# A change to a kernel

A Trainium2 kernel in Tile for eight cores. Each change is traced through the code before it is run; then its result is given, and at the end why.

## The inputs

From the reference program:

~~~python
D_MODEL = 1024
BATCH = 1
SEQ = 1024
DEPTH = 2
GRID_W = 64
N_MIXERS = 2
NA_HEADS = 16
NA_HEAD_DIM = D_MODEL // NA_HEADS
NA_KH = 8
NA_KW = 16
DA_HEADS = 8
DA_HEAD_DIM = D_MODEL // (2 * DA_HEADS)
Q_BLOCK = 128
T5_BUCKETS = 32
T5_MAX_DIST = 128
D_FF = 2816
CONV_WIDTH = 3
PLE_DIM = 256
N_NORMS = 5
N_A_LAYERS = (DEPTH + 1) // 2
N_B_LAYERS = DEPTH // 2
EPS = 1e-6
kernel_name = "hybrid_natten_diffattn_convglu_encoder"
_drawn_inputs = setup_float32
def setup_float32(seed: int = 0) -> dict:
    key = jax.random.key(0)
    ks = jax.random.split(key, 20)
    f32 = jnp.float32
    D, F = D_MODEL, D_FF
    nrm = lambda k, s: jax.random.normal(k, s, f32)
    return {
        'x': nrm(ks[0], (BATCH, SEQ, D)),
        'p': nrm(ks[1], (DEPTH, BATCH, SEQ, PLE_DIM)),
        'norm_g': 1.0 + 0.05 * nrm(ks[2], (DEPTH, N_NORMS, D)),
        'na_w_qkv': nrm(ks[3], (N_A_LAYERS, D, 3 * D)) * D ** -0.5,
        'na_rpb': 0.1 * nrm(ks[4], (N_A_LAYERS, NA_HEADS, 2 * NA_KH - 1, 2 * NA_KW - 1)),
        'na_w_o': nrm(ks[5], (N_A_LAYERS, D, D)) * D ** -0.5,
        'da_w_qkv': nrm(ks[6], (N_B_LAYERS, D, 3 * D)) * D ** -0.5,
        'da_lambda': 0.1 * nrm(ks[7], (N_B_LAYERS, 4, DA_HEAD_DIM)),
        'da_subln_g': 1.0 + 0.05 * nrm(ks[8], (N_B_LAYERS, 2 * DA_HEAD_DIM)),
        'da_w_o': nrm(ks[9], (N_B_LAYERS, D, D)) * D ** -0.5,
        't5_table': 0.1 * nrm(ks[10], (T5_BUCKETS, DA_HEADS)),
        'ffn_w_in': nrm(ks[11], (DEPTH, D, 2 * F)) * D ** -0.5,
        'ffn_conv_w': nrm(ks[12], (DEPTH, CONV_WIDTH, F)) * CONV_WIDTH ** -0.5,
        'ffn_conv_b': 0.02 * nrm(ks[13], (DEPTH, F)),
        'ffn_w_out': nrm(ks[14], (DEPTH, F, D)) * F ** -0.5,
        'ple_w_gate': nrm(ks[15], (DEPTH, D, D)) * D ** -0.5,
        'ple_w_proj': nrm(ks[16], (DEPTH, PLE_DIM, D)) * PLE_DIM ** -0.5,
    }
def setup_float32(seed=0):
    import zlib
    import numpy as np
    out = dict(_drawn_inputs(seed))
    spreads = {}
    factors = {'t5_table': 3.679, 'ffn_conv_b': 3.834}
    for name, (base, spread) in spreads.items():
        noise = np.random.default_rng([zlib.crc32(name.encode()), seed]).standard_normal(out[name].shape)
        drawn = base * np.exp(spread * noise) if base else spread * noise
        out[name] = __import__('jax').numpy.asarray(drawn.astype(out[name].dtype))
    for name, factor in factors.items():
        out[name] = (out[name] * factor).astype(out[name].dtype)
    return out
def setup_inputs():
    return {k: jnp.asarray(v).astype(jnp.bfloat16) for k, v in setup_float32(0).items()}
~~~

## The kernel

This version passes the check below. Parts that the changes do not touch are left out, as marked.

~~~python
# ... lines 1 to 12 stand in the diff
T5_RUNS = [(-1023, 15), (-90, 14), (-63, 13), (-45, 12), (-31, 11), (-22, 10), (-15, 9), (-11, 8), (-7, 7),
           (-6, 6), (-5, 5), (-4, 4), (-3, 3), (-2, 2), (-1, 1), (0, 0), (1, 17), (2, 18), (3, 19), (4, 20),
           (5, 21), (6, 22), (7, 23), (8, 24), (12, 25), (16, 26), (23, 27), (32, 28), (46, 29), (64, 30), (91, 31)]
def input_shard_spec():
    c8 = ("core_a", "core_b", "hbm")
    return {
# ... lines 19 to 24 stand in the diff
    return np.asarray(a, dtype=np.float32).astype(ml_dtypes.bfloat16)
def _onehot():
    oh = np.zeros((32, 2048), np.float32)
    ends = [r for r, _ in T5_RUNS[1:]] + [1024]
    for (s, b), e in zip(T5_RUNS, ends):
        oh[b, s + 1023:e + 1023] = 1.0
    return oh
def _mask():
    qc = 63 - np.arange(64)
    cs = np.clip(qc - 8, 0, 48)
    kc = np.arange(64)
    ok = (kc[None] >= cs[:, None]) & (kc[None] < cs[:, None] + 16)
    m = np.where(ok, 0.0, NEG).astype(np.float32)
    return np.concatenate([m, m], 0)
# ... lines 39 to 44 stand in the diff
    flip_d = nc.inline_tensor(_np_bf16(np.eye(128)[::-1]), name="c_flip")
    onehot_d = nc.inline_tensor(_np_bf16(_onehot()), name="c_onehot")
    mask_d = nc.inline_tensor(_np_bf16(_mask()), name="c_mask")
    rpb_s = nc.dram_tensor("rpb_s", [30, 192], BF)
    t5_s = nc.dram_tensor("t5_s", [1, 2304], BF)
# ... lines 50 to 56 stand in the diff
        st = es.enter_context(tc.sbuf_pool(name="stat", bufs=4))
        xall = b16.tile([128, 8, 1024], BF, name="xall", tag="b16")
# ... lines 59 to 110 stand in the diff
            for q in range(4):
                t = wp.tile([128, 2, 1024], BF, name="wff", tag="wff")
# ... lines 113 to 148 stand in the diff
            r = st.tile([128, w], F32, name="rs", tag=f"rs{w}")
            nc.gpsimd.tensor_tensor(out=r[:], in0=ms[:], in1=neghalf[:, 0:w], op=A.pow)
            return r
        prmT = []
        def make_prm(l, ps):
            pt = ps.tile([128, 128], BF, name="tr", tag="tr")
            nc.tensor.transpose(pt[:], prm[l][:], ident[:])
            t = cp.tile([128, 128], F32, name=f"prmT{l}")
            nc.vector.tensor_copy(t[:], pt[:])
            prmT.append(t)
        def gcol(l, n, k):
            return prmT[l][:, 88 + n * 8 + k:88 + n * 8 + k + 1]
        QT = ap_.tile([128, 1024], BF, name="QT", tag="QT")
        KT = ap_.tile([128, 1024], BF, name="KT", tag="KT")
        V = ap_.tile([128, 8, 128], BF, name="V", tag="V")
        hT = b16.tile([128, 8, 1024], BF, name="hT", tag="b16")
        osend = ap_.tile([128, 8, 128], BF, name="osend0", tag="osend")
        with tc.psum_pool(name="psA", bufs=2) as ps:
            make_prm(0, ps)
            for half in range(2):
# ... lines 169 to 175 stand in the diff
                        nc.vector.tensor_tensor_reduce(out=jk[:], in0=xall[:, t, :], in1=xall[:, t, :], scale=1.0,
# ... lines 177 to 182 stand in the diff
                    nc.vector.tensor_scalar(out=h[:], in0=xall[:, half * 4 + t4, :], scalar1=r[:, t4:t4 + 1],
                                            scalar2=None, op0=A.mult)
                    hs.append(h)
                for k in range(8):
                    pt = ps.tile([128, 512], BF, name="tr", tag="tr")
                    for t4 in range(4):
                        nc.tensor.transpose(pt[:, t4 * 128:(t4 + 1) * 128], hs[t4][:, k * 128:(k + 1) * 128], ident[:])
                    dst = hT[:, k, half * 512:(half + 1) * 512]
                    if k % 2 == 0:
                        nc.scalar.activation(dst, pt[:], AF.Copy, scale=gcol(0, 0, k))
                    else:
                        nc.vector.tensor_scalar(out=dst, in0=pt[:], scalar1=gcol(0, 0, k), scalar2=None, op0=A.mult)
                sl = slice(half * 512, (half + 1) * 512)
                pq = ps.tile([128, 512], F32, name="pq", tag="pq")
                pk = ps.tile([128, 512], F32, name="pk", tag="pk")
                pv = ps.tile([128, 4, 128], F32, name="pv", tag="pv")
                for k in range(8):
                    nc.tensor.matmul(pk[:], lhsT=wqkv0[:, k, 1, :], rhs=hT[:, k, sl], start=(k == 0), stop=(k == 7))
                for k in range(8):
                    nc.tensor.matmul(pq[:], lhsT=wqkv0[:, k, 0, :], rhs=hT[:, k, sl], start=(k == 0), stop=(k == 7))
                nc.vector.tensor_copy(KT[:, sl], pk[:])
                nc.scalar.activation(QT[:, sl].rearrange("p (c j) -> p c j", j=128),
                                     pq[:].rearrange("p (c j) -> p c j", j=128)[:, :, ::-1], AF.Copy, scale=0.125)
                for t4 in range(4):
                    t = half * 4 + t4
                    for k in range(8):
                        nc.tensor.matmul(pv[:, t4, :], lhsT=hT[:, k, t * 128:(t + 1) * 128], rhs=wqkv0[:, k, 2, :],
                                         start=(k == 0), stop=(k == 7))
                nc.vector.tensor_copy(V[:, half * 4:half * 4 + 4, :], pv[:])
        with tc.psum_pool(name="psB", bufs=2, reuse_waits="tile") as ps:
            for c in range(8):
                if c < 2:
                    r0, nr, joff = 0, 8, 6 - 2 * c
                elif c >= 6:
                    r0, nr, joff = 8, 8, 8 - 2 * c + 6
                else:
                    r0, nr, joff = 2 * c - 4, 9, None
                nk = nr * 64
                k0 = r0 * 64
                po = ps.tile([128, 128], F32, name="po", tag="po", bufs=1)
                rr = st.tile([128, 2], F32, name="rr", tag="rr")
                sS = []
                for h in range(2):
                    S = ps.tile([128, 576], F32, name="S", tag="S")
                    sS.append(S)
                for n0 in range(0, nk, 512):
                    n1 = min(nk, n0 + 512)
                    for h in range(2):
# ... lines 231 to 237 stand in the diff
                                                   in1=bias.rearrange("p r c -> p (r c)"), scale=-1.0, scalar=3.0e38,
                                                   op0=A.add, op1=A.min, accum_out=nm[:])
                    E = wk.tile([128, 576], BF, name="E", tag="E")
                    sm = st.tile([128, 1], F32, name="sm", tag="sm")
                    nc.scalar.activation(E[:, 0:nk], sb[:, 0:nk], AF.Exp, bias=nm[:], scale=-1.0, accum_out=sm[:])
                    nc.vector.reciprocal(out=rr[:, h:h + 1], in_=sm[:])
                    pt = ps.tile([128, 640], BF, name="pt", tag="pt")
                    PT = wk.tile([128, 5, 128], BF, name="PT", tag="PT")
                    nfull = nk // 128
                    for j in range(nfull):
                        nc.tensor.transpose(pt[:, j * 128:(j + 1) * 128], E[:, j * 128:(j + 1) * 128], ident[:])
                    if nk % 128:
                        nc.tensor.transpose(pt[0:64, 512:640], E[:, 512:576], ident[:])
                    eng = nc.vector if (c + h) % 2 == 0 else nc.scalar
                    cpy = nc.vector.tensor_copy if (c + h) % 2 == 0 else nc.scalar.copy
# ... lines 253 to 257 left out
                                         rhs=V[:, k0 // 128 + j, h * 64:(h + 1) * 64], start=(j == 0),
                                         stop=(j == nfull - 1 and nk % 128 == 0))
                    if nk % 128:
                        nc.tensor.matmul(po[:, h * 64:(h + 1) * 64], lhsT=PT[0:64, 4, :],
                                         rhs=V[0:64, k0 // 128 + 4, h * 64:(h + 1) * 64], start=False, stop=True)
                o = wk.tile([128, 128], BF, name="o", tag="o")
                for h in range(2):
                    nc.vector.tensor_scalar(out=o[:, h * 64:(h + 1) * 64], in0=po[:, h * 64:(h + 1) * 64],
                                            scalar1=rr[:, h:h + 1], scalar2=None, op0=A.mult)
# ... lines 267 to 279 stand in the diff
            for n in range(2):
                s = slice(n * 512, (n + 1) * 512)
                jk = wk.tile([128, 512], BF, name="jk2", tag="jk2")
                nc.scalar.activation(jk[:], psy[n][:], AF.Square, accum_out=ss[:, n:n + 1])
                nc.vector.tensor_tensor(out=tmp[:, s], in0=psy[n][:], in1=g[:, s], op=A.mult)
            tot = st.tile([128, 1], F32, name="tot", tag="tot")
            nc.vector.tensor_tensor(out=tot[:], in0=ss[:, 0:1], in1=ss[:, 1:2], op=A.add)
            r = rstd_of(tot[:], D)
            ss2 = st.tile([128, 2], F32, name="ssn2", tag="ssn2")
            for n in range(2):
                s = slice(n * 512, (n + 1) * 512)
                nc.vector.scalar_tensor_tensor(out=outt[:, s], in0=tmp[:, s], scalar=r[:], in1=res[:, s],
                                               op0=A.mult, op1=A.add)
                jk = wk.tile([128, 512], BF, name="jk2", tag="jk2")
                nc.scalar.activation(jk[:], outt[:, s], AF.Square, accum_out=ss2[:, n:n + 1])
            tot2 = st.tile([128, 1], F32, name="tot", tag="tot")
            nc.vector.tensor_tensor(out=tot2[:], in0=ss2[:, 0:1], in1=ss2[:, 1:2], op=A.add)
            return rstd_of(tot2[:], D)
        def norm_T(xt, r, l, n, dst, ps):
            h = wk.tile([128, 1024], BF, name="hn", tag="h", bufs=4)
            nc.vector.tensor_scalar(out=h[:], in0=xt[:], scalar1=r[:], scalar2=None, op0=A.mult)
            for k in range(8):
                pt = ps.tile([128, 128], BF, name="tr", tag="tr")
                nc.tensor.transpose(pt[:], h[:, k * 128:(k + 1) * 128], ident[:])
                if k % 2 == 0:
                    nc.scalar.activation(dst(k), pt[:], AF.Copy, scale=gcol(l, n, k))
                else:
                    nc.vector.tensor_scalar(out=dst(k), in0=pt[:], scalar1=gcol(l, n, k), scalar2=None, op0=A.mult)
        def ppart(l, W, ps):
            pT = wk.tile([128, 2, 128], BF, name="pT", tag="pT")
            for k in range(2):
                pt = ps.tile([128, 128], BF, name="tr", tag="tr")
                nc.tensor.transpose(pt[:], W["p"][:, k * 128:(k + 1) * 128], ident[:])
                nc.vector.tensor_copy(pT[:, k, :], pt[:])
            pp = ap_.tile([128, 1024], BF, name="pp", tag="pp")
            for n in range(2):
                y = ps.tile([128, 512], F32, name="y", tag="y")
                for k in range(2):
                    nc.tensor.matmul(y[:], lhsT=pT[:, k, :], rhs=W["proj"][:, k, n * 512:(n + 1) * 512],
# ... lines 319 to 398 stand in the diff
                    s = slice(n * 512, (n + 1) * 512)
                    y = ps.tile([128, 512], F32, name="y", tag="y")
# ... lines 401 to 432 stand in the diff
                nc.vector.tensor_tensor_reduce(out=lj[:], in0=lam[:, 2 * i, :], in1=lam[:, 2 * i + 1, :], scale=1.0,
                                               scalar=0.0, op0=A.mult, op1=A.add, accum_out=sl_[:, i:i + 1])
            el = st.tile([128, 2], F32, name="el", tag="el")
# ... lines 436 to 449 stand in the diff
        osend1 = ap_.tile([128, 8, 128], BF, name="osend1", tag="osend")
# ... lines 451 to 464 stand in the diff
            pv = [ps.tile([128, 4, 128], F32, name=f"pv{i}") for i in range(2)]
            def mov(k, half):
                return xg[:, k // 2, 4 * half:4 * half + 4, (k % 2) * 128:(k % 2) * 128 + 128]
            for k in range(8):
                for j, dst in ((1, pk), (0, pq)):
                    for half in range(2):
                        nc.tensor.matmul(dst[half][:], lhsT=wqkv1[:, k, j, :], rhs=mov(k, half), start=(k == 0),
                                         stop=(k == 7))
            for half in range(2):
                s = slice(half * 512, (half + 1) * 512)
                nc.vector.tensor_copy(KT1[:, s], pk[half][:])
                nc.scalar.activation(QT1[:, s].rearrange("p (c j) -> p c j", j=128),
                                     pq[half][:].rearrange("p (c j) -> p c j", j=128)[:, :, ::-1], AF.Copy,
                                     scale=0.125)
            for t in range(8):
                for k in range(8):
                    nc.tensor.matmul(pv[t // 4][:, t % 4, :],
                                     lhsT=xg[:, k // 2, t, (k % 2) * 128:(k % 2) * 128 + 128],
                                     rhs=wqkv1[:, k, 2, :], start=(k == 0), stop=(k == 7))
            for half in range(2):
                nc.scalar.copy(V1[:, 4 * half:4 * half + 4, :], pv[half][:])
        with tc.psum_pool(name="psI", bufs=1, reuse_waits="tile") as ps:
            for i in range(8):
                E, dg = [], []
                Ss = [ps.tile([128, 1024], F32, name="S", tag="S", bufs=2) for _ in range(2)]
# ... lines 490 to 494 left out
                for m in range(2):
                    sb = wk.tile([128, 1024], F32, name="sb1", tag="sb1")
                    nm = st.tile([128, 1], F32, name="nm", tag="nm")
                    nc.vector.tensor_tensor_reduce(out=sb[:], in0=Ss[m][:], in1=TT[:, 896 - 128 * i:1920 - 128 * i],
                                                   scale=-1.0, scalar=3.0e38, op0=A.add, op1=A.min, accum_out=nm[:])
                    e = wk.tile([128, 1024], BF, name="e", tag="h", bufs=4)
                    sm = st.tile([128, 1], F32, name="sm", tag="sm")
                    nc.scalar.activation(e[:], sb[:], AF.Exp, bias=nm[:], scale=-1.0, accum_out=sm[:])
                    r = st.tile([128, 1], F32, name="r", tag="r")
                    nc.vector.reciprocal(out=r[:], in_=sm[:])
                    if m == 1:
                        nc.vector.tensor_tensor(out=r[:], in0=r[:], in1=lamn[:], op=A.mult)
                    d = wk.tile([128, 128], BF, name="d", tag="d", bufs=4)
                    nc.vector.tensor_scalar(out=d[:], in0=flip[:], scalar1=r[:], scalar2=None, op0=A.mult)
                    E.append(e)
                    dg.append(d)
# ... lines 511 to 515 left out
                wT = wk.tile([128, 8, 128], BF, name="wT", tag="wT")
                nc.scalar.copy(wT[:], pw[:])
                po = ps.tile([128, 128], F32, name="po", tag="po")
                for j in range(8):
                    nc.tensor.matmul(po[:], lhsT=wT[:, j, :], rhs=V1[:, j, :], start=(j == 0), stop=(j == 7))
                jk = wk.tile([128, 128], F32, name="jk3", tag="jk3")
                ss = st.tile([128, 1], F32, name="ss1", tag="ss1")
                nc.scalar.activation(jk[:], po[:], AF.Square, accum_out=ss[:])
                r = rstd_of(ss[:], 128)
                o = wk.tile([128, 128], BF, name="o", tag="o")
                nc.vector.tensor_scalar(out=o[:], in0=po[:], scalar1=r[:], scalar2=None, op0=A.mult)
# ... lines 527 to 533 stand in the diff
            inc = cc.remote_dma_broadcast_einops(fin[:], xf[:], remote_sem=recv, repeat="R p f -> S p R f")
            cc.wait_inc(recv, inc, acquire=[fin[:]])
        nc.sync.dma_start(out=out[0].rearrange("(r p) f -> p r f", p=128), in_=fin[:])
~~~

## The check

Each version is built for the chip and then run in the instruction-level simulator with its race detector on. The run must end, and the outputs must be finite and agree with the reference within bounds. A version can fail by a data race, a semaphore race, a deadlock, NaN or inf, wrong values, a read of memory that it has not written, or a refusal by the build. The simulator fills memory that was never written with NaN and refuses most reads of bytes that still belong to an earlier tile. Tile gives a tile its slot at its first write; tiles of one tag take their slots in the order in which the code first writes them, while other ready work may be reordered; a deadlock over slots is found when the kernel is built.

## Change 1, to the kernel above

~~~diff
--- before.py
+++ after.py
@@ -1,12 +1,13 @@
 import numpy as np
 from concourse import bass, mybir
+from concourse.libnrt import PhysicalAddress, get_dma_mask_from_physical
 BF = mybir.dt.bfloat16
 F32 = mybir.dt.float32
 A = mybir.AluOpType
 AF = mybir.ActivationFunctionType
 GROUP = [list(range(8))]
 D = 1024
-NCH = 22
+NCH = 11
 EPS = 1e-6
 LAMBDA_INIT = 0.8 - 0.6 * float(np.exp(-0.3))
 NEG = -1.0e30
@@ -19,6 +20,9 @@
         "p": (None, None, c8, None),
         "na_rpb": (None, c8, None, None),
         "t5_table": (None, c8),
+        "ffn_conv_w": (None, None, "hbm"),
+        "ffn_conv_b": (None, "hbm"),
+        "ffn_w_out": (None, "hbm", None),
     }
 def _np_bf16(a):
     import ml_dtypes
@@ -39,6 +43,8 @@
 def kernel(tc, ins, outs):
     nc = tc.nc
     pid = nc.partition_id()
+    par = pid % 2
+    mate = (pid // 2) * 2 + 1 - par
     out = outs[0]
     x_d = ins["x"]
     identity_d = nc.inline_tensor(_np_bf16(np.eye(128)), name="c_ident")
@@ -50,7 +56,7 @@
     from contextlib import ExitStack
     with ExitStack() as es:
         cp = es.enter_context(tc.sbuf_pool(name="const", bufs=1))
-        wp = es.enter_context(tc.sbuf_pool(name="wff", bufs=15))
+        wp = es.enter_context(tc.sbuf_pool(name="wff", bufs=16))
         b16 = es.enter_context(tc.sbuf_pool(name="b16", bufs=2))
         ap_ = es.enter_context(tc.sbuf_pool(name="act", bufs=1))
         wk = es.enter_context(tc.sbuf_pool(name="work", bufs=2))
@@ -59,52 +65,59 @@
         wqkv0 = cp.tile([128, 8, 3, 128], BF, name="wqkv0")
         wqkv1 = cp.tile([128, 8, 3, 128], BF, name="wqkv1")
         ident = cp.tile([128, 128], BF, name="ident")
-        nc.scalar.dma_start(out=ident[:], in_=identity_d[:, :])
         flip = cp.tile([128, 128], BF, name="flip")
-        nc.scalar.dma_start(out=flip[:], in_=flip_d[:, :])
         prm = [cp.tile([128, 128], BF, name=f"prm{l}") for l in range(2)]
         def load_prm(l, eng):
-            eng.dma_start(out=prm[l][0:66, :], in_=ins["ffn_conv_w"][l].rearrange("t (j p) -> (t j) p", p=128))
-            eng.dma_start(out=prm[l][66:88, :], in_=ins["ffn_conv_b"][l].rearrange("(j p) -> j p", p=128))
             eng.dma_start(out=prm[l][88:128, :], in_=ins["norm_g"][l].rearrange("n (k p) -> (n k) p", p=128))
-        load_prm(0, nc.scalar)
+            eng.dma_start(out=prm[l][0:33, :], in_=ins["ffn_conv_w"][l].rearrange("t (j p) -> (t j) p", p=128))
+            eng.dma_start(out=prm[l][33:44, :], in_=ins["ffn_conv_b"][l].rearrange("(j p) -> j p", p=128))
         def load_qkv(w, src, j, eng):
             eng.dma_start(out=w[:, :, j, :],
                           in_=src[0, :, bass.ds(pid * 128 + j * 1024, 128)].rearrange("(k p) c -> p k c", p=128))
+        for l in range(2):
+            nc.gpsimd.memset(prm[l][:], 0.0)
+        neghalf = cp.tile([128, 8], F32, name="neghalf")
+        nc.gpsimd.memset(neghalf[:], -0.5)
+        rp = cp.tile([32, 192], BF, name="rp")
+        nc.gpsimd.memset(rp[:], 0.0)
+        nc.scalar.dma_start(out=ident[:], in_=identity_d[:, :])
+        load_prm(0, nc.scalar)
         for t in range(4):
             nc.sync.dma_start(out=xall[:, t, :], in_=x_d[0, t * 128:(t + 1) * 128, :])
-        for j in range(3):
-            load_qkv(wqkv0, ins["na_w_qkv"], j, nc.sync)
+        nc.sync.dma_start(out=rp[0:30, 64:95], in_=ins["na_rpb"][0].rearrange("h r c -> (h r) c"))
+        load_qkv(wqkv0, ins["na_w_qkv"], 1, nc.sync)
+        load_qkv(wqkv0, ins["na_w_qkv"], 0, nc.sync)
+        nc.sync.dma_start(out=rpb_s[:, :], in_=rp[0:30, :])
         for t in range(4, 8):
             nc.sync.dma_start(out=xall[:, t, :], in_=x_d[0, t * 128:(t + 1) * 128, :])
-        neghalf = cp.tile([128, 8], F32, name="neghalf")
-        nc.gpsimd.memset(neghalf[:], -0.5)
+        load_qkv(wqkv0, ins["na_w_qkv"], 2, nc.sync)
         mask = cp.tile([128, 64], BF, name="mask")
-        nc.scalar.dma_start(out=mask[:], in_=mask_d[:, :])
-        rp = cp.tile([32, 192], BF, name="rp")
-        nc.vector.memset(rp[:], 0.0)
-        nc.scalar.dma_start(out=rp[0:30, 64:95], in_=ins["na_rpb"][0].rearrange("h r c -> (h r) c"))
-        nc.scalar.dma_start(out=rpb_s[:, :], in_=rp[0:30, :])
+        nc.sync.dma_start(out=mask[:], in_=mask_d[:, :])
+        nc.sync.dma_start(out=flip[:], in_=flip_d[:, :])
         tg = [wk.tile([128, 14, 64], BF, name=f"tg{h}", tag="h", bufs=4) for h in range(2)]
-        te = [cp.tile([128, 14, 64], BF, name=f"te{h}") for h in range(2)]
+        te = cp.tile([128, 2, 14, 64], BF, name="te", tag="te")
         ti = [cp.tile([128, 9, 64], BF, name=f"ti{h}") for h in range(2)]
-        for h in range(2):
-            for rho in range(2):
-                off = (h * 15 + (1 - rho)) * 192 + 16
-                src = bass.AP(tensor=rpb_s, offset=off, ap=[[1, 64], [192, 14], [1, 64]])
-                nc.scalar.dma_start(out=tg[h][(1 - rho) * 64:(2 - rho) * 64], in_=src)
-            nc.gpsimd.tensor_tensor(out=te[h][:], in0=tg[h][:],
-                                    in1=mask[:].unsqueeze(1).to_broadcast([128, 14, 64]), op=A.add)
-            nc.gpsimd.tensor_copy(ti[h][:], te[h][:, 2:11, :])
-            nc.gpsimd.memset(ti[h][64:128, 8, :], NEG)
-            nc.gpsimd.memset(ti[h][0:64, 0, :], NEG)
+        def load_tables():
+            for h in range(2):
+                for rho in range(2):
+                    off = (h * 15 + (1 - rho)) * 192 + 16
+                    src = bass.AP(tensor=rpb_s, offset=off, ap=[[1, 64], [192, 14], [1, 64]])
+                    nc.sync.dma_start(out=tg[h][(1 - rho) * 64:(2 - rho) * 64], in_=src)
+        def make_tables():
+            for h in range(2):
+                nc.gpsimd.tensor_tensor(out=te[:, h], in0=tg[h][:],
+                                        in1=mask[:].unsqueeze(1).to_broadcast([128, 14, 64]), op=A.add)
+            for h in range(2):
+                nc.gpsimd.tensor_copy(ti[h][:], te[:, h, 2:11, :])
+                nc.gpsimd.memset(ti[h][64:128, 8, :], NEG)
+                nc.gpsimd.memset(ti[h][0:64, 0, :], NEG)
+        load_tables()
         xres = ap_.tile([128, 1024], BF, name="xres", tag="xres")
-        nc.scalar.dma_start(out=xres[:], in_=x_d[0, bass.ds(pid * 128, 128), :])
         gb = [[None, None], [None, None]]
-        for l in range(2):
+        def load_gb(l):
             for i, n in enumerate((1, 3)):
-                g = cp.tile([128, 1024], BF, name=f"gb{l}{i}")
-                nc.scalar.dma_start(out=g[:], in_=ins["norm_g"][l, n:n + 1, :].to_broadcast([128, 1024]))
+                g = cp.tile([128, 1024], BF, name=f"gb{l}{i}", tag=f"gb{i}")
+                nc.sync.dma_start(out=g[:], in_=ins["norm_g"][l, n:n + 1, :].to_broadcast([128, 1024]))
                 gb[l][i] = g
         def load_big(src):
             ts = []
@@ -113,36 +126,56 @@
                 nc.sync.dma_start(out=t[:], in_=src[256 * q:256 * (q + 1), :].rearrange("(k p) c -> p k c", p=128))
                 ts.append(t)
             return ts
-        def load_win(l, c0):
+        def load_win(l, cols):
             t = wp.tile([128, 8, 256], BF, name="wff", tag="wff")
-            nc.sync.dma_start(out=t[:], in_=ins["ffn_w_in"][l, :, c0:c0 + 256].rearrange("(k p) c -> p k c", p=128))
+            at = 0
+            for c0, n in cols:
+                nc.sync.dma_start(out=t[:, :, at:at + n],
+                                  in_=ins["ffn_w_in"][l, :, bass.ds(par * 1408 + c0, n)]
+                                  .rearrange("(k p) c -> p k c", p=128))
+                at += n
             return t
         def load_wout(l, g):
+            n = 2 if g < 5 else 1
             t = wp.tile([128, 2, 1024], BF, name="wff", tag="wff")
-            nc.sync.dma_start(out=t[:], in_=ins["ffn_w_out"][l, 256 * g:256 * g + 256, :]
+            nc.sync.dma_start(out=t[:, 0:n, :], in_=ins["ffn_w_out"][l, 256 * g:256 * g + 128 * n, :]
                               .rearrange("(k p) c -> p k c", p=128))
             return t
-        def load_layer_tail(l, wo_src):
+        def load_tail1(l, wo_src):
             w = {}
             w["proj"] = wp.tile([128, 2, 1024], BF, name="wff", tag="wff")
             nc.sync.dma_start(out=w["proj"][:], in_=ins["ple_w_proj"][l].rearrange("(k p) c -> p k c", p=128))
             w["p"] = cp.tile([128, 256], BF, name=f"p{l}")
             nc.sync.dma_start(out=w["p"][:], in_=ins["p"][l, 0])
             w["wo"] = load_big(wo_src)
-            w["val"], w["gate"], w["out"] = [], [], []
-            for g in range(11):
-                w["val"].append(load_win(l, 2816 + 256 * g))
-                if g >= 1:
-                    w["gate"].append(load_win(l, 256 * (g - 1)))
-            w["gate"].append(load_win(l, 2560))
-            for g in range(11):
-                w["out"].append(load_wout(l, g))
+            val, gate = {}, {}
+            for kind, g in (("v", 0), ("v", 1), ("v", 2), ("g", 0), ("g", 1), ("v", 3), ("g", 2), ("v", 4), ("g", 3),
+                            ("g", 4)):
+                t = load_win(l, [((2816 if kind == "v" else 0) + 256 * g, 256)])
+                for i in range(2):
+                    (val if kind == "v" else gate)[2 * g + i] = t[:, :, i * 128:(i + 1) * 128]
+            t = load_win(l, [(1280, 128), (2816 + 1280, 128)])
+            gate[10], val[10] = t[:, :, 0:128], t[:, :, 128:256]
+            w["val"], w["gate"] = val, gate
+            return w
+        def load_tail2(l, w):
+            w["out"] = [load_wout(l, g) for g in range(6)]
             w["plegate"] = load_big(ins["ple_w_gate"][l])
-            return w
-        W0 = load_layer_tail(0, ins["na_w_o"][0])
+        W0 = load_tail1(0, ins["na_w_o"][0])
+        nc.sync.dma_start(out=xres[:], in_=x_d[0, bass.ds(pid * 128, 128), :])
+        load_gb(0)
         for j in range(3):
             load_qkv(wqkv1, ins["da_w_qkv"], j, nc.sync)
         load_prm(1, nc.sync)
+        t5 = cp.tile([128, 1], BF, name="t5")
+        oh = cp.tile([128, 512], BF, name="oh")
+        for q in range(4):
+            nc.sync.dma_start(out=t5[32 * q:32 * q + 32, :], in_=ins["t5_table"][:, :])
+            nc.sync.dma_start(out=oh[32 * q:32 * q + 32, :], in_=onehot_d[:, 512 * q:512 * q + 512])
+        lam = cp.tile([128, 4, 64], BF, name="lam")
+        nc.sync.dma_start(out=lam[:], in_=ins["da_lambda"].rearrange("o a d -> o (a d)").to_broadcast([128, 256]))
+        sg = cp.tile([128, 1], BF, name="sg")
+        nc.sync.dma_start(out=sg[:], in_=ins["da_subln_g"].rearrange("o d -> d o"))
         def rstd_of(ss, n, w=1):
             ms = st.tile([128, w], F32, name="ms", tag=f"ms{w}")
             nc.vector.tensor_scalar(out=ms[:], in0=ss, scalar1=1.0 / n, scalar2=EPS, op0=A.mult, op1=A.add)
@@ -169,7 +202,7 @@
                 ss = st.tile([128, 4], F32, name="ss", tag="ss4")
                 for t4 in range(4):
                     t = half * 4 + t4
-                    jk = wk.tile([128, 1024], BF, name="jk", tag="jk")
+                    jk = wk.tile([128, 1024], BF, name="jk", tag="jk", bufs=1)
                     if t4 % 2 == 0:
                         nc.scalar.activation(jk[:], xall[:, t, :], AF.Square, accum_out=ss[:, t4:t4 + 1])
                     else:
@@ -177,6 +210,8 @@
                                                        scalar=0.0, op0=A.mult, op1=A.add,
                                                        accum_out=ss[:, t4:t4 + 1])
                 r = rstd_of(ss[:], D, 4)
+                if half == 1:
+                    make_tables()
                 hs = []
                 for t4 in range(4):
                     h = wk.tile([128, 1024], BF, name="h", tag="h", bufs=4)
@@ -231,7 +266,7 @@
                         nc.tensor.matmul(sS[h][:, n0:n1], lhsT=QT[h * 64:(h + 1) * 64, c * 128:(c + 1) * 128],
                                          rhs=KT[h * 64:(h + 1) * 64, k0 + n0:k0 + n1], start=True, stop=True)
                 for h in range(2):
-                    bias = ti[h][:] if joff is None else te[h][:, joff:joff + 8, :]
+                    bias = ti[h][:] if joff is None else te[:, h, joff:joff + 8, :]
                     sb = wk.tile([128, 576], F32, name="sb", tag="sb1")
                     nm = st.tile([128, 1], F32, name="nm", tag="nm")
                     nc.vector.tensor_tensor_reduce(out=sb[:, 0:nk], in0=sS[h][:, 0:nk],
@@ -267,13 +302,24 @@
                 pot = ps.tile([128, 128], F32, name="pot", tag="pot", bufs=1)
                 nc.tensor.matmul(pot[:], lhsT=o[:], rhs=flip[:], start=True, stop=True)
                 nc.scalar.copy(osend[:, c, :], pot[:])
-        def a2a(osend, name):
-            orecv = ap_.tile([128, 8, 128], BF, name=name, tag="orecv")
-            with tc.collective(replica_groups=GROUP, shared_outs=[orecv[:]], sems=1) as cc:
-                (recv,) = cc.sems
-                inc = cc.remote_dma_broadcast_einops(orecv[:], osend[:], remote_sem=recv, rearrange="R p S f -> S p R f")
-                cc.wait_inc(recv, inc, acquire=[orecv[:]])
-            return orecv
+        def a2a(cc, sem, osend, orecv):
+            inc = cc.remote_dma_broadcast_einops(orecv[:], osend[:], remote_sem=sem, rearrange="R p S f -> S p R f")
+            cc.wait_inc(sem, inc, acquire=[orecv[:]])
+        def swap(cc, sem, dst, src):
+            for arm in tc.SwitchCoreId([mybir.EngineType.Pool], n=128):
+                phys = arm.pa.phys
+                pa = PhysicalAddress.from_phys(phys ^ 1)
+                cc.remote_dma(dst, src, remote_sem=sem, pid=pa.pnc, routing_id=pa.rid,
+                              dma_engine_mask=get_dma_mask_from_physical(phys, phys ^ 1))
+            cc.wait_inc(sem, 16, acquire=[dst])
+        def recv_bufs(l):
+            b = {}
+            b["o"] = ap_.tile([128, 8, 128], BF, name=f"orecv{l}", tag="orecv")
+            b["h2"] = ap_.tile([128, 8, 130], BF, name=f"h2P{l}", tag="h2P")
+            b["y"] = [ap_.tile([128, 512], BF, name=f"yr{l}{n}", tag=f"yr{n}") for n in range(2)]
+            b["every"] = ap_.tile([128, 10, 16], BF, name=f"every{l}")
+            nc.gpsimd.memset(b["every"][:], 0.0)
+            return b, [b["o"][:], b["h2"][:], b["y"][0][:], b["y"][1][:], b["every"][:]]
         def norm_add(psy, g, res, outt):
             ss = st.tile([128, 2], F32, name="ssn", tag="ssn")
             tmp = wk.tile([128, 1024], F32, name="tmp", tag="sb1")
@@ -319,80 +365,98 @@
                                      start=(k == 0), stop=(k == 1))
                 nc.scalar.copy(pp[:, n * 512:(n + 1) * 512], y[:])
             return pp
-        def layer_tail(l, W, osend, res):
-            orecv = a2a(osend, f"orecv{l}")
-            h2T = ap_.tile([128, 8, 130], BF, name=f"h2T{l}", tag="h2T")
+        def layer_tail(l, W, osend, res, cc, sems, B):
+            a2a(cc, sems[0], osend, B["o"])
+            orecv, hP, every = B["o"], B["h2"], B["every"]
+            hO = ap_.tile([128, 8, 130], BF, name=f"h2O{l}", tag="h2O")
+            nc.gpsimd.memset(hO[:], 0.0)
             edges = ap_.tile([128, 16], BF, name=f"edges{l}")
-            every = ap_.tile([128, 10, 16], BF, name=f"every{l}")
-            nc.gpsimd.memset(every[:], 0.0)
-            x1 = ap_.tile([128, 1024], F32, name="x1", tag="x1")
+            x1 = ap_.tile([128, 1024], F32, name=f"x1{l}", tag=("xA", "xB")[l])
             with tc.psum_pool(name=f"psC{l}", bufs=2, reuse_waits="tile") as ps:
                 pp = ppart(l, W, ps)
+                if l == 0:
+                    layer1_prep(ps)
                 py = [ps.tile([128, 512], F32, name="y", tag="y") for _ in range(2)]
                 for n in range(2):
                     for k in range(8):
-                        nc.tensor.matmul(py[n][:], lhsT=orecv[:, k, :], rhs=W["wo"][k // 2][:, k % 2, n * 512:(n + 1) * 512],
+                        nc.tensor.matmul(py[n][:], lhsT=orecv[:, k, :],
+                                         rhs=W["wo"][k // 2][:, k % 2, n * 512:(n + 1) * 512],
                                          start=(k == 0), stop=(k == 7))
                 r2 = norm_add(py, gb[l][0], res, x1)
-                norm_T(x1, r2, l, 2, lambda k: h2T[:, k, 1:129], ps)
+                norm_T(x1, r2, l, 2, lambda k: hO[:, k, 1:129], ps)
+            swap(cc, sems[1], hP[:], hO[:])
             ev = edges[:].rearrange("p (k e) -> p k e", e=2)
-            nc.gpsimd.tensor_copy(ev[:, :, 0:1], h2T[:, :, 1:2])
-            nc.gpsimd.tensor_copy(ev[:, :, 1:2], h2T[:, :, 128:129])
-            with tc.collective(replica_groups=GROUP, shared_outs=[every[:]], sems=1) as cc:
-                (recv,) = cc.sems
-                inc = cc.remote_dma_broadcast_einops(every[:, 1:9, :], edges[:], remote_sem=recv,
-                                                     repeat="R p f -> S p R f")
-                cc.wait_inc(recv, inc, acquire=[every[:]])
+            nc.vector.tensor_copy(ev[:, :, 0:1], hO[:, :, 1:2])
+            nc.vector.tensor_copy(ev[:, :, 1:2], hO[:, :, 128:129])
+            inc = cc.remote_dma_broadcast_einops(every[:, 1:9, :], edges[:], remote_sem=sems[2],
+                                                 repeat="R p f -> S p R f")
+            cc.wait_inc(sems[2], inc, acquire=[every[:]])
             evv = every[:].rearrange("p s (k e) -> p s k e", e=2)
-            nc.vector.tensor_copy(h2T[:, :, 0:1], evv[:, bass.ds(pid, 1), :, 1:2].rearrange("p s k e -> p (s k) e"))
-            nc.vector.tensor_copy(h2T[:, :, 129:130],
-                                  evv[:, bass.ds(pid + 2, 1), :, 0:1].rearrange("p s k e -> p (s k) e"))
-            x2 = ap_.tile([128, 1024], F32, name="x2", tag="x2")
-            with tc.psum_pool(name=f"psD{l}", bufs=2, reuse_waits="tile") as ps:
+            for h, c in ((hO, pid), (hP, mate)):
+                nc.vector.tensor_copy(h[:, :, 0:1], evv[:, bass.ds(c, 1), :, 1:2].rearrange("p s k e -> p (s k) e"))
+                nc.vector.tensor_copy(h[:, :, 129:130],
+                                      evv[:, bass.ds(c + 2, 1), :, 0:1].rearrange("p s k e -> p (s k) e"))
+            load_tail2(l, W)
+            x2 = ap_.tile([128, 1024], F32, name=f"x2{l}", tag=("xB", "xA")[l])
+            with tc.psum_pool(name=f"psD{l}", bufs=3, reuse_waits="tile") as ps:
                 vals = {}
-                def do_val(g):
-                    pv = ps.tile([128, 2, 128], F32, name="pv", tag="pv", bufs=3)
-                    for i in range(2):
-                        for k in range(8):
-                            nc.tensor.matmul(pv[:, i, :], lhsT=W["val"][g][:, k, i * 128:(i + 1) * 128],
-                                             rhs=h2T[:, k, 1:129], start=(k == 0), stop=(k == 7))
-                    vals[g] = pv
-                gv = ap_.tile([128, NCH, 128], BF, name="gv", tag="gv")
-                do_val(0)
-                do_val(1)
-                for g in range(11):
-                    pg = ps.tile([128, 2, 130], F32, name="pg", tag="pg")
-                    t2 = wk.tile([128, 2, 128], F32, name="t2", tag="t2")
-                    for i in range(2):
+                def do_val(g, sides):
+                    if g not in vals:
+                        vals[g] = ps.tile([128, 2, 2, 128], F32, name="pv", tag="pv")
+                    for i in range(2 if g < 5 else 1):
+                        for s in sides:
+                            for k in range(8):
+                                nc.tensor.matmul(vals[g][:, i, s, :], lhsT=W["val"][2 * g + i][:, k, :],
+                                                 rhs=(hO, hP)[s][:, k, 1:129], start=(k == 0), stop=(k == 7))
+                gv = ap_.tile([128, NCH, 2, 128], BF, name="gv", tag="gv")
+                for g in range(3):
+                    do_val(g, (0,))
+                P = prmT[l]
+                for g in range(6):
+                    if g < 3:
+                        do_val(g, (1,))
+                    n = 2 if g < 5 else 1
+                    t2 = wk.tile([128, 2, 2, 128], F32, name="t2", tag="t2")
+                    for i in range(n):
                         j = 2 * g + i
-                        for k in range(8):
-                            nc.tensor.matmul(pg[:, i, :], lhsT=W["gate"][g][:, k, i * 128:(i + 1) * 128],
-                                             rhs=h2T[:, k, :], start=(k == 0), stop=(k == 7))
-                    for i in range(2):
-                        j = 2 * g + i
-                        P = prmT[l]
-                        t0 = wk.tile([128, 128], F32, name="t0", tag="t0")
-                        nc.scalar.activation(t0[:], pg[:, i, 1:129], AF.Identity, scale=P[:, 22 + j:23 + j],
-                                             bias=P[:, 66 + j:67 + j])
-                        t1 = wk.tile([128, 128], F32, name="t1", tag="t1")
-                        nc.vector.scalar_tensor_tensor(out=t1[:], in0=pg[:, i, 0:128], scalar=P[:, j:j + 1],
+                        pg = ps.tile([128, 2, 130], F32, name="pg", tag="pg")
+                        for s in range(2):
+                            for k in range(8):
+                                nc.tensor.matmul(pg[:, s, :], lhsT=W["gate"][j][:, k, :], rhs=(hO, hP)[s][:, k, :],
+                                                 start=(k == 0), stop=(k == 7))
+                        t0 = wk.tile([128, 2, 128], F32, name="t0", tag="t0")
+                        nc.scalar.activation(t0[:], pg[:, :, 1:129], AF.Identity, scale=P[:, 11 + j:12 + j],
+                                             bias=P[:, 33 + j:34 + j])
+                        t1 = wk.tile([128, 2, 128], F32, name="t1", tag="t1")
+                        nc.vector.scalar_tensor_tensor(out=t1[:], in0=pg[:, :, 0:128], scalar=P[:, j:j + 1],
                                                        in1=t0[:], op0=A.mult, op1=A.add)
-                        nc.vector.scalar_tensor_tensor(out=t2[:, i, :], in0=pg[:, i, 2:130],
-                                                       scalar=P[:, 44 + j:45 + j], in1=t1[:], op0=A.mult, op1=A.add)
-                    ge = wk.tile([128, 2, 128], BF, name="ge", tag="ge")
-                    nc.scalar.activation(ge[:], t2[:], AF.Gelu_apprx_tanh)
-                    nc.vector.tensor_tensor(out=gv[:, 2 * g:2 * g + 2, :], in0=vals[g][:], in1=ge[:], op=A.mult)
-                    if g + 2 < 11:
-                        do_val(g + 2)
-                py = [ps.tile([128, 512], F32, name="yf", tag="yf") for _ in range(2)]
-                for j in range(NCH):
-                    for n in range(2):
-                        nc.tensor.matmul(py[n][:], lhsT=gv[:, j, :],
+                        nc.vector.scalar_tensor_tensor(out=t2[:, i], in0=pg[:, :, 2:130],
+                                                       scalar=P[:, 22 + j:23 + j], in1=t1[:], op0=A.mult, op1=A.add)
+                    ge = wk.tile([128, 2, 2, 128], BF, name="ge", tag="ge")
+                    nc.scalar.activation(ge[:, 0:n], t2[:, 0:n], AF.Gelu_apprx_tanh)
+                    nc.vector.tensor_tensor(out=gv[:, 2 * g:2 * g + n], in0=vals[g][:, 0:n], in1=ge[:, 0:n], op=A.mult)
+                    if g + 3 < 6:
+                        do_val(g + 3, (0, 1))
+                def wout(py, s, n, stop):
+                    for j in range(NCH):
+                        nc.tensor.matmul(py[:], lhsT=gv[:, j, s, :],
                                          rhs=W["out"][j // 2][:, j % 2, n * 512:(n + 1) * 512],
-                                         start=(j == 0), stop=(j == NCH - 1))
+                                         start=(j == 0), stop=(stop and j == NCH - 1))
+                ys = [ap_.tile([128, 512], BF, name=f"ys{l}{n}", tag=f"ys{n}") for n in range(2)]
+                for n in range(2):
+                    yP = ps.tile([128, 512], F32, name="yf", tag="yf", bufs=2)
+                    wout(yP, 1, n, True)
+                    nc.scalar.copy(ys[n][:, 0:256], yP[:, 0:256])
+                    nc.vector.tensor_copy(ys[n][:, 256:512], yP[:, 256:512])
+                    swap(cc, sems[3 + n], B["y"][n][:], ys[n][:])
+                py = [ps.tile([128, 512], F32, name="yo", tag="pv") for _ in range(2)]
+                for n in range(2):
+                    wout(py[n], 0, n, False)
+                for n in range(2):
+                    nc.tensor.matmul(py[n][:], lhsT=ident[:], rhs=B["y"][n][:], start=False, stop=True)
                 r4 = norm_add(py, gb[l][1], x1, x2)
             h4T = ap_.tile([128, 8, 128], BF, name=f"h4T{l}", tag="hkT")
-            x3 = ap_.tile([128, 1024], BF if l == 1 else F32, name=f"x3{l}", tag="x3" if l == 0 else "xres")
+            x3 = ap_.tile([128, 1024], BF if l == 1 else F32, name=f"x3{l}", tag="xA" if l == 0 else "xres")
             with tc.psum_pool(name=f"psE{l}", bufs=2, reuse_waits="tile") as ps:
                 norm_T(x2, r4, l, 4, lambda k: h4T[:, k, :], ps)
                 for n in range(2):
@@ -401,32 +465,26 @@
                     for k in range(8):
                         nc.tensor.matmul(y[:], lhsT=h4T[:, k, :], rhs=W["plegate"][k // 2][:, k % 2, s], start=(k == 0),
                                          stop=(k == 7))
-                    th = wk.tile([128, 512], F32, name="th", tag="th")
+                    th = wk.tile([128, 512], F32, name="th", tag="t2")
                     nc.scalar.activation(th[:], y[:], AF.Tanh, scale=0.5)
                     nc.vector.tensor_scalar(out=th[:], in0=th[:], scalar1=0.5, scalar2=0.5, op0=A.mult, op1=A.add)
                     nc.vector.tensor_tensor(out=th[:], in0=th[:], in1=pp[:, s], op=A.mult)
                     nc.vector.tensor_tensor(out=x3[:, s], in0=th[:], in1=x2[:, s], op=A.add)
             return x3
-        x3 = layer_tail(0, W0, osend, xres)
-        W1 = load_layer_tail(1, ins["da_w_o"][0])
-        TT = cp.tile([128, 1920], BF, name="TT")
+        TT = cp.tile([128, 1920], BF, name="TT", tag="te")
         lamn = cp.tile([128, 1], F32, name="lamn")
         subg = cp.tile([128, 1], F32, name="subg")
-        with tc.psum_pool(name="psF", bufs=2, reuse_waits="tile") as ps:
+        def layer1_prep(ps):
             make_prm(1, ps)
-            t5 = cp.tile([32, 1], BF, name="t5")
-            nc.gpsimd.dma_start(out=t5[:], in_=ins["t5_table"][:, :])
-            oh = wk.tile([32, 2048], BF, name="oh", tag="sb1")
-            nc.gpsimd.dma_start(out=oh[:], in_=onehot_d[:, :])
-            brow = wk.tile([1, 2048], BF, name="brow", tag="sb1")
-            for n in range(4):
-                y = ps.tile([1, 512], F32, name="y", tag="y")
-                nc.tensor.matmul(y[:], lhsT=t5[:], rhs=oh[:, n * 512:(n + 1) * 512], start=True, stop=True)
-                nc.vector.tensor_copy(brow[:, n * 512:(n + 1) * 512], y[:])
-            nc.gpsimd.dma_start(out=t5_s[:, 0:2048], in_=brow[:])
-            nc.gpsimd.dma_start(out=TT[:], in_=bass.AP(tensor=t5_s, offset=0, ap=[[1, 128], [1, 1920]]))
-            lam = cp.tile([128, 4, 64], BF, name="lam")
-            nc.gpsimd.dma_start(out=lam[:], in_=ins["da_lambda"].rearrange("o a d -> o (a d)").to_broadcast([128, 256]))
+            brow = cp.tile([128, 4, 4], BF, name="brow")
+            y = ps.tile([128, 4, 4], F32, name="yb", tag="y")
+            for q in range(4):
+                s = slice(32 * q, 32 * q + 32)
+                for n in range(4):
+                    nc.tensor.matmul(y[:, q, n:n + 1], lhsT=oh[s, n::4], rhs=t5[s, :], start=True, stop=True)
+            nc.vector.tensor_copy(brow[:], y[:])
+            nc.sync.dma_start(out=t5_s[0, 0:2048].rearrange("(q p n) -> p q n", q=4, n=4), in_=brow[:])
+            nc.sync.dma_start(out=TT[:], in_=bass.AP(tensor=t5_s, offset=0, ap=[[1, 128], [1, 1920]]))
             sl_ = st.tile([128, 2], F32, name="sl", tag="sl")
             lj = wk.tile([128, 64], F32, name="lj", tag="lj")
             for i in range(2):
@@ -436,14 +494,19 @@
             nc.scalar.activation(el[:], sl_[:], AF.Exp)
             nc.vector.tensor_tensor(out=lamn[:], in0=el[:, 1:2], in1=el[:, 0:1], op=A.subtract)
             nc.vector.tensor_scalar(out=lamn[:], in0=lamn[:], scalar1=-LAMBDA_INIT, scalar2=None, op0=A.add)
-            sg = cp.tile([128, 1], BF, name="sg")
-            nc.gpsimd.dma_start(out=sg[:], in_=ins["da_subln_g"].rearrange("o d -> d o"))
             nc.vector.tensor_scalar(out=subg[:], in0=sg[:], scalar1=1.0 - LAMBDA_INIT, scalar2=None, op0=A.mult)
+        B0, sh0 = recv_bufs(0)
+        with tc.collective(replica_groups=GROUP, shared_outs=sh0, sems=5) as cc:
+            x3 = layer_tail(0, W0, osend, xres, cc, cc.sems, B0)
+        load_gb(1)
+        es_cc = ExitStack()
+        B1, sh1 = recv_bufs(1)
+        xg = b16.tile([128, 4, 8, 256], BF, name="xg", tag="b16")
+        cc = es_cc.enter_context(tc.collective(replica_groups=GROUP, shared_outs=sh1 + [xg[:]], sems=9))
         h1T = ap_.tile([128, 8, 128], BF, name="h1T", tag="hkT")
-        xg = b16.tile([128, 4, 8, 256], BF, name="xg", tag="b16")
         with tc.psum_pool(name="psG", bufs=2, reuse_waits="tile") as ps:
             ss = st.tile([128, 1], F32, name="ss1", tag="ss1")
-            jk = wk.tile([128, 1024], BF, name="jk", tag="jk")
+            jk = wk.tile([128, 1024], BF, name="jk", tag="jk", bufs=1)
             nc.scalar.activation(jk[:], x3[:], AF.Square, accum_out=ss[:])
             r = rstd_of(ss[:], D)
             norm_T(x3, r, 1, 0, lambda k: h1T[:, k, :], ps)
@@ -451,14 +514,14 @@
         QT1 = ap_.tile([128, 1024], BF, name="QT1", tag="QT")
         KT1 = ap_.tile([128, 1024], BF, name="KT1", tag="KT")
         V1 = ap_.tile([128, 8, 128], BF, name="V1", tag="V")
-        with tc.collective(replica_groups=GROUP, shared_outs=[xg[:]], sems=4) as cc:
-            incs = []
-            for q in range(4):
-                incs.append(cc.remote_dma_broadcast_einops(
-                    xg[:, q], h1T[:, 2 * q:2 * q + 2, :].rearrange("p k t -> p (k t)"), remote_sem=cc.sems[q],
-                    repeat="R p f -> S p R f"))
-            for q in range(4):
-                cc.wait_inc(cc.sems[q], incs[q], acquire=[xg[:, q]])
+        incs = []
+        for q in range(4):
+            incs.append(cc.remote_dma_broadcast_einops(
+                xg[:, q], h1T[:, 2 * q:2 * q + 2, :].rearrange("p k t -> p (k t)"), remote_sem=cc.sems[q],
+                repeat="R p f -> S p R f"))
+        for q in range(4):
+            cc.wait_inc(cc.sems[q], incs[q], acquire=[xg[:, q]])
+        W1 = load_tail1(1, ins["da_w_o"][0])
         with tc.psum_pool(name="psH", bufs=1, reuse_waits="tile") as ps:
             pq = [ps.tile([128, 512], F32, name=f"pq{i}") for i in range(2)]
             pk = [ps.tile([128, 512], F32, name=f"pk{i}") for i in range(2)]
@@ -527,7 +590,8 @@
                 pot = ps.tile([128, 128], BF, name="pot", tag="pot")
                 nc.tensor.transpose(pot[:], o[:], ident[:])
                 nc.vector.tensor_scalar(out=osend1[:, i, :], in0=pot[:], scalar1=subg[:], scalar2=None, op0=A.mult)
-        xf = layer_tail(1, W1, osend1, x3)
+        xf = layer_tail(1, W1, osend1, x3, cc, cc.sems[4:], B1)
+        es_cc.close()
         fin = b16.tile([128, 8, 1024], BF, name="fin", tag="b16")
         with tc.collective(replica_groups=GROUP, shared_outs=[fin[:]], sems=1) as cc:
             (recv,) = cc.sems
~~~

### Trace

1. The diff, in order.
- Header: `NCH` becomes 11. The conv weights, conv bias and `ffn_w_out` are sharded over `"hbm"`. `par` and `mate` are new, and `wff` goes to 16 slots.
- Loads: `prm` is zeroed, then filled at rows 0:33, 33:44 and 88:128. `te` becomes one tile. `make_tables()` moves into `half == 1`. `gb` shares tags between layers, and `load_win` takes column lists.
- Prep: `t5` and `oh` are spread over four partition groups.
- `layer_tail`: pair `swap`, `hO`/`hP`, FFN by halves, `ys`/`yr`, tags `xA`/`xB`.
- `layer1_prep`: 16 small matmuls into one PSUM tile `y`, and `TT` on tag `te`.
- Collectives: 5 semaphores for layer 0, 9 for layer 1.

2. Parameter columns. Three taps times 11 chunks give rows 0..32, and the bias takes 33..43. The readers use `P[:, j:j + 1]`, `11 + j`, `22 + j` and `33 + j` with j up to 10, so 43 is the last. Rows 44..87 are memset before the transpose, and `gcol` still starts at 88. All are written before they are read.

3. Weight columns. Gate chunks for g=0..4 start at `par*1408 + 256*g`; values add 2816. The last tile takes 1280..1407 of each. For par=1 the final value column ends at 1408+2816+1408=5632, which is 2F exactly. `w["out"]` for g=5 fills one of its two parts, and j=10 reads part 0 of tile 5. Bounds and bytes agree.

4. Do the `wff` slots lock? Layer 0 takes proj 1, wo 4, windows 11: 16 slots. `load_tail2` adds six out tiles and four plegate tiles. Tiles 17..21 follow proj and wo; out[5] and plegate follow value and gate windows. Those are last read by `do_val` and the gate matmuls, and neither needs out[5] or plegate. Layer 1's loads come after. No cycle.

5. Do the `h` slots lock? The tag has 4 buffers. tg0 and tg1 are written first, then h0 and h1 of half 0, while h2 needs tg0 released. The release is `te[:, h]` written from `tg[h][:]`, coded in half 1. That Pool work reads only tg and mask. Even if the half-1 `pow` stands in front of it, that needs `ss` from `xall` and `jk` and nothing of h. This is ready work that may go ahead, so h2 is eventually freed.

6. `TT` on tag `te`. te is 2·14·64·2 = 3584 bytes and TT is 3840. The last te reader is in psB, coded before `layer1_prep`. `gb` of layer 1 likewise loads after both layer-0 `norm_add` calls. For `xA`/`xB`: x1(0) is read by the second `norm_add` before x3(0); x3(0) is read as `res` before x2(1) is written. Lifetimes are ordered.

7. Exchange. Layer 0 uses sems[0] for a2a, [1] for the h2 swap, [2] for edges, [3] and [4] for the two y swaps, each once. Layer 1 uses 0..3 for xg and 4..8 for the same five. Each wait thus has one stream. `hO` is zeroed before `swap` sends all 130 columns; `hP` edges are rewritten after `acquire=[dst]` with the mate's index. The receive tiles are declared in `shared_outs` before any send. The inner behaviour of `SwitchCoreId` is not printed.

8. psD banks. `pv` [2,2,128] F32 is 2048 bytes, 3 banks; `pg` 1040 bytes, 3 banks; `yf` 2. Eight in all. In `pv` and `pg` each sub-group finishes its eight k before the next start, so clearing bits costs nothing. The two `yo` accumulations left open are in separate tiles, hence separate banks, and the identity matmul adds the swapped half there. The contraction is complete.

9. SBUF space. `wff` grows by 4096 and ys/yr by 4096, while gb, th, the third x tile, TT and a `jk` buffer go. Growth is small or negative, so no sum is needed.

10. `layer1_prep`, values. `lhsT=oh[s, n::4]` is 32 by 128 and `rhs=t5[s, :]` is 32 by 1, so y[p,q,n] is the table value at 512q+4p+n, matching the store's `(q p n)`. The numbers would be right if the writes landed.

11. The same lines, by array position. `s = slice(32 * q, 32 * q + 32)`, so the operands start at partitions 0, 32, 64 and 96 with K=32. Per the Trainium skill's TensorE page, the start partition chooses the row tile, and matmuls in distinct row groups run concurrently, starting about 4 ns apart. All 16 outputs go to `y[:, q, n:n + 1]`. The tile has 4·4·4=64 bytes per partition, so it lies in one bank, and M=128 reaches all four quadrants. First trips: q=0, n=0..3 write from row tile 0; then q=1, n=0 from row tile 32 into the same bank; last, q=3, n=3 from row tile 96.

12. Does anything order q=0,n=3 before q=1,n=0? Both are TensorE writes with no copy or wait between; the only reader is `tensor_copy(brow[:], y[:])` after all 16. Tile gives a TensorE pair queue order only, which is insufficient across row tiles. The PSUM page of the Trainium skill says different row tiles may not access one bank at once and that software must order them: collisions give an error, or at one or two columns silently wrong sums. Disjoint columns do not help, because the bank quadrant is the unit.

13. Contrast with the attention scores: they too alternate row tiles at partitions 0 and 64, but each head has its own `S` tile and hence its own banks. The removed code used `t5` [32,1] at partition 0 only, one row tile. Here nothing separates the four.

14. Forecast. Slots, indices, lifetimes and semaphores close. The one fault that stands is four row tiles writing one PSUM bank unordered in `layer1_prep`, present on every schedule because no wait lies between. The remaining doubt is whether the detector reports such narrow writes. The expected first failure is a PSUM bank conflict.

Verdict before the run: it fails with a data race (chance of passing: 32 in 100).

### Result

The version failed with a data race.

~~~text
concourse.bass_interp.WorkerRaceCondition: Worker process crashed during simulation: 1 (exit code 1), 2 (exit code 1), 3 (exit code 1), 4 (exit code 1), 5 (exit code 1), 6 (exit code 1), 7 (exit code 1), 8 (exit code 1)
Worker 1 raised bass_rust.PsumBankConflict: PSUM bank conflict (core 0): PE WRITE(yb_951) and the earlier PE WRITE(yb_951) both use PSUM bank 2, partitions 0-31, and nothing orders them: the earlier instruction is PE instruction #696 and engine PE is only synchronized with PE instructions through #682. PSUM collision: two Tensor Engine matmuls from different row tiles (stationary operands at SBUF partitions 0 and 32, tiling mode 32x128) write the same PSUM bank quadrant (partitions 0-127 and 0-127) without ordering. The PE array runs different row tiles of one tiling mode concurrently; on trn2 [cut]
Prior Instruction I-955 :  PE Matmult out=[dt.float32@yb_951_set+3:[[16, 128], [1, 1]]] in=[dt.bfloat16@t5_208_set:[[1, 32], [1, 1]], dt.bfloat16@oh_209_set+3:[[512, 32], [4, 128]]] start_tensor_calc=True stop_tensor_calc=True tile_size=(32, 128) tile_position=(0, 0) ldweights=False  layer=timed_kernel
Current Instruction I-956 :  PE Matmult wait:S[DMAHW4_88]>=112 out=[dt.float32@yb_951_set+4:[[16, 128], [1, 1]]] in=[dt.bfloat16@t5_208_set+32:[[1, 32], [1, 1]], dt.bfloat16@oh_209_set+16384:[[512, 32], [4, 128]]] start_tensor_calc=True stop_tensor_calc=True tile_size=(32, 128) tile_position=(32, 0) ldweights=False  layer=timed_kernel
Prior Instruction Traceback:
File "kernel.py", line 500, in kernel
x3 = layer_tail(0, W0, osend, xres, cc, cc.sems, B0)
File "kernel.py", line 378, in layer_tail
layer1_prep(ps)
File "kernel.py", line 484, in layer1_prep
nc.tensor.matmul(y[:, q, n:n + 1], lhsT=oh[s, n::4], rhs=t5[s, :], start=True, stop=True)
Curre
~~~

## Trying a fix

Step 12 already found this. I-955 is the write q=0, n=3 from row tile 0; I-956 is q=1, n=0 from row tile 32. Both write yb_951 in PSUM bank 2, with PE #696 unordered. Each q needs its own y tile, copied into brow before its slot returns.

~~~diff
--- before.py
+++ after.py
@@ -478,10 +478,10 @@
             make_prm(1, ps)
             brow = cp.tile([128, 4, 4], BF, name="brow")
-            y = ps.tile([128, 4, 4], F32, name="yb", tag="y")
             for q in range(4):
                 s = slice(32 * q, 32 * q + 32)
+                y = ps.tile([128, 4], F32, name="yb", tag="y")
                 for n in range(4):
-                    nc.tensor.matmul(y[:, q, n:n + 1], lhsT=oh[s, n::4], rhs=t5[s, :], start=True, stop=True)
-            nc.vector.tensor_copy(brow[:], y[:])
+                    nc.tensor.matmul(y[:, n:n + 1], lhsT=oh[s, n::4], rhs=t5[s, :], start=True, stop=True)
+                nc.vector.tensor_copy(brow[:, q, :], y[:])
             nc.sync.dma_start(out=t5_s[0, 0:2048].rearrange("(q p n) -> p q n", q=4, n=4), in_=brow[:])
             nc.sync.dma_start(out=TT[:], in_=bass.AP(tensor=t5_s, offset=0, ap=[[1, 128], [1, 1920]]))
~~~

Adjacent row tiles now write different banks. When q=2 or q=3 reuses a slot, its matmul waits for the earlier tile's copy, which itself waits for the matmuls. Tags tr and y stay at two banks each, so PSUM does not grow, and brow keeps its layout. The first fault ended the run before the pair swaps, the halved FFN and the layer 1 collectives were checked, so a hidden fault there is the main doubt. Chance of passing: 73 in 100.

The patched version passed the check.

The run confirms that one `y` tile per q removes the bank conflict, and that nothing hidden behind it fails the check; the patched version was not run on a chip. The patch cures the fault. In the patched code q=2 and q=3 wait for the copies of q=0 and q=1, and one copy into `brow` becomes four. The code shows no other place to mend.

## Why change 1 failed

The deciding rule, in both the message and the Trainium skill's PSUM page, is that different row tiles of one tiling mode must not write one bank quadrant at once, and that software must order them. Before the change `t5` was [32, 1] at partition 0, so every such matmul ran in one row tile. On a chip the failing form can harm: the PSUM page measured silently wrong sums at 1-2 columns, and these matmuls write one.

The trace in hindsight. The forecast was right. Steps 11 and 12 decided it, and they hold.

Step 9 is loose, "gb, th, the third x tile, TT and a `jk` buffer go": `gb` keeps two of its four slots, `th` moves to tag `t2` and TT, 3840 bytes, to tag `te`, so what goes is separate space. It also leaves out growth: a second h2 tile of 2080 bytes, `oh` as its own tile, and `t0`, `t1`, `t2` and `ge` at twice their size. The space still sufficed, since the version was built and ran. Steps 12 and 14 say that no wait lies between the two writes; the later one does wait, but on a DMA semaphore, which does not order it after the earlier one.

Step 14's doubt, whether the detector reports such narrow writes, is settled: it does, at one column. Step 7 rested on `SwitchCoreId`, whose inner behaviour is not printed. Steps 4 to 8 find no other fault, and the pass of the patched version, which changes none of those places, agrees.

To carry over. When a change spreads small-K matmul operands over start partitions 0, 32, 64 and 96, check that no two row tiles of one tiling mode write one PSUM bank quadrant, or that something orders the writes; disjoint columns and TensorE queue order do not suffice.
